# Indexer scores of the sparse-attention layer: key layout and per-head-pair matmuls

A Trainium2 kernel in Tile, reviewed for correctness before it was run.

## The reference

~~~python
import math
import jax
import jax.numpy as jnp
from jax import lax
import numpy as np
D_MODEL = 2048
BATCH = 1
SEQ = 256
DEPTH = 2
MEM_LEN = 256
EPS = 1e-6
ROPE_THETA = 10000.0
POOL_WINDOWS = (2, 4, 8, 16)
POOL_GROUPS = len(POOL_WINDOWS)
POOL_GC = D_MODEL // POOL_GROUPS
N_HEADS = 16
HEAD_DIM = D_MODEL // N_HEADS
IDX_HEADS = 16
IDX_DIM = 64
TOPK_MAX = 256
Q_BLOCK = 128
X_HEADS = 4
X_HEAD_DIM = 128
FFN_HIDDEN = ((8 * D_MODEL + 3 * 256 - 1) // (3 * 256)) * 256
ATTN_SPLITS = (N_HEADS * HEAD_DIM, HEAD_DIM, HEAD_DIM, IDX_HEADS * IDX_DIM, IDX_DIM, IDX_HEADS)
ATTN_IN = sum(ATTN_SPLITS)
N_POOL_LAYERS = (DEPTH + 1) // 2
N_ATTN_LAYERS = DEPTH // 2
kernel_name = 'hybrid_pool_dsa_memxattn_trunk'
def rms_norm(x, g):
    xf = x.astype(jnp.float32)
    y = xf * lax.rsqrt(jnp.mean(xf * xf, axis=-1, keepdims=True) + EPS)
    return (y * g.astype(jnp.float32)).astype(x.dtype)
def rope_tables(positions, dim):
    inv_freq = ROPE_THETA ** (-(jnp.arange(0, dim, 2, dtype=jnp.float32) / dim))
    ang = positions.astype(jnp.float32)[..., None] * inv_freq
    return jnp.cos(ang), jnp.sin(ang)
def apply_rope(x, cos, sin):
    xf = x.astype(jnp.float32)
    x1, x2 = jnp.split(xf, 2, axis=-1)
    out = jnp.concatenate([x1 * cos - x2 * sin, x2 * cos + x1 * sin], axis=-1)
    return out.astype(x.dtype)
def pool_mixer(h, w, scale):
    B, S, D = h.shape
    hg = h.reshape(B, S, POOL_GROUPS, POOL_GC).astype(jnp.float32)
    c = jnp.concatenate([jnp.zeros((B, 1, POOL_GROUPS, POOL_GC), jnp.float32),
                         jnp.cumsum(hg, axis=1)], axis=1)
    t = jnp.arange(S)
    means = []
    for g, win in enumerate(POOL_WINDOWS):
        lo = jnp.maximum(t + 1 - win, 0)
        cnt = (t + 1 - lo).astype(jnp.float32)
        means.append((c[:, 1:, g] - c[:, lo, g]) / cnt[None, :, None])
    diff = (jnp.stack(means, axis=2) - hg).astype(h.dtype)
    y = jnp.einsum('bsgc,gcd->bsgd', diff, w).reshape(B, S, D)
    return y * scale
def dsa_attention(h, w_in, w_out, cos_a, sin_a, cos_i, sin_i):
    B, S, _ = h.shape
    proj = h @ w_in
    bounds = list(np.cumsum(ATTN_SPLITS)[:-1])
    q, k, v, qi, ki, wi = jnp.split(proj, bounds, axis=-1)
    q = apply_rope(q.reshape(B, S, N_HEADS, HEAD_DIM), cos_a[:, :, None, :], sin_a[:, :, None, :])
    k = apply_rope(k, cos_a, sin_a)
    qi = apply_rope(qi.reshape(B, S, IDX_HEADS, IDX_DIM), cos_i[:, :, None, :], sin_i[:, :, None, :])
    ki = apply_rope(ki, cos_i, sin_i)
    wi = wi * (IDX_HEADS ** -0.5 * IDX_DIM ** -0.5)
    topk = min(TOPK_MAX, S // 4)
    n_blocks = S // Q_BLOCK
    key_pos = jnp.arange(S)
    att_scale = HEAD_DIM ** -0.5
    gather = jax.vmap(lambda src, ids: src[ids])
    def block(start):
        q_b = lax.dynamic_slice_in_dim(q, start, Q_BLOCK, axis=1)
        qi_b = lax.dynamic_slice_in_dim(qi, start, Q_BLOCK, axis=1)
        wi_b = lax.dynamic_slice_in_dim(wi, start, Q_BLOCK, axis=1)
        q_pos = start + jnp.arange(Q_BLOCK)
        causal = key_pos[None, :] <= q_pos[:, None]
        rel = jax.nn.relu(jnp.einsum('bqhd,bsd->bqhs', qi_b, ki))
        iscore = jnp.einsum('bqh,bqhs->bqs', wi_b, rel).astype(jnp.float32)
        iscore = jnp.where(causal[None], iscore, -jnp.inf)
        _, idx = lax.top_k(iscore, topk)
        valid = idx <= q_pos[None, :, None]
        k_sel = gather(k, idx)
        v_sel = gather(v, idx)
        logits = jnp.einsum('bqhd,bqkd->bqhk', q_b, k_sel).astype(jnp.float32) * att_scale
        logits = jnp.where(valid[:, :, None, :], logits, -jnp.inf)
        p = jax.nn.softmax(logits, axis=-1).astype(v_sel.dtype)
        return jnp.einsum('bqhk,bqkd->bqhd', p, v_sel)
    out = lax.map(block, jnp.arange(n_blocks) * Q_BLOCK)
    out = jnp.moveaxis(out, 0, 1).reshape(B, S, N_HEADS * HEAD_DIM)
    return out @ w_out
def memory_cross_attention(h, memn, w_q, w_kv, w_o):
    B, S, _ = h.shape
    M = memn.shape[1]
    q = (h @ w_q).reshape(B, S, X_HEADS, X_HEAD_DIM)
    kv = (memn @ w_kv).reshape(B, M, 2, X_HEADS, X_HEAD_DIM)
    k, v = kv[:, :, 0], kv[:, :, 1]
    logits = jnp.einsum('bshd,bmhd->bhsm', q, k).astype(jnp.float32) * (X_HEAD_DIM ** -0.5)
    p = jax.nn.softmax(logits, axis=-1).astype(v.dtype)
    out = jnp.einsum('bhsm,bmhd->bshd', p, v).reshape(B, S, X_HEADS * X_HEAD_DIM)
    return out @ w_o
def swiglu(h, w_in, w_out):
    g, u = jnp.split(h @ w_in, 2, axis=-1)
    return (jax.nn.silu(g) * u) @ w_out
def setup_inputs(seed: int = 0) -> dict:
    key = jax.random.key(seed)
    ks = jax.random.split(key, 17)
    def nrm(k, shape, fan_in):
        return jax.random.normal(k, shape, jnp.float32) * (fan_in ** -0.5)
    def gain(k, shape):
        return 1.0 + 0.02 * jax.random.normal(k, shape, jnp.float32)
    x = jax.random.normal(ks[0], (BATCH, SEQ, D_MODEL), jnp.float32)
    mem = jax.random.normal(ks[1], (BATCH, MEM_LEN, D_MODEL), jnp.float32)
    positions = (jax.random.randint(ks[2], (BATCH, 1), 0, 1024, dtype=jnp.int32)
                 + jnp.arange(SEQ, dtype=jnp.int32)[None, :])
    return {
        'x': x,
        'mem': mem,
        'positions': positions,
        'norm_mix': gain(ks[3], (DEPTH, D_MODEL)),
        'norm_xattn': gain(ks[4], (DEPTH, D_MODEL)),
        'norm_ffn': gain(ks[5], (DEPTH, D_MODEL)),
        'norm_memory': gain(ks[6], (D_MODEL,)),
        'norm_final': gain(ks[7], (D_MODEL,)),
        'pool_w': nrm(ks[8], (N_POOL_LAYERS, POOL_GROUPS, POOL_GC, POOL_GC), POOL_GC),
        'pool_scale': 1.0 + 0.1 * jax.random.normal(ks[9], (N_POOL_LAYERS, D_MODEL), jnp.float32),
        'attn_w_in': nrm(ks[10], (N_ATTN_LAYERS, D_MODEL, ATTN_IN), D_MODEL),
        'attn_w_out': nrm(ks[11], (N_ATTN_LAYERS, N_HEADS * HEAD_DIM, D_MODEL), N_HEADS * HEAD_DIM),
        'xattn_w_q': nrm(ks[12], (DEPTH, D_MODEL, X_HEADS * X_HEAD_DIM), D_MODEL),
        'xattn_w_kv': nrm(ks[13], (DEPTH, D_MODEL, 2 * X_HEADS * X_HEAD_DIM), D_MODEL),
        'xattn_w_o': nrm(ks[14], (DEPTH, X_HEADS * X_HEAD_DIM, D_MODEL), X_HEADS * X_HEAD_DIM),
        'ffn_w_in': nrm(ks[15], (DEPTH, D_MODEL, 2 * FFN_HIDDEN), D_MODEL),
        'ffn_w_out': nrm(ks[16], (DEPTH, FFN_HIDDEN, D_MODEL), FFN_HIDDEN),
    }
def reference(x, mem, positions, norm_mix, norm_xattn, norm_ffn, norm_memory, norm_final,
              pool_w, pool_scale, attn_w_in, attn_w_out, xattn_w_q, xattn_w_kv, xattn_w_o,
              ffn_w_in, ffn_w_out):
    cos_a, sin_a = rope_tables(positions, HEAD_DIM)
    cos_i, sin_i = rope_tables(positions, IDX_DIM)
    memn = rms_norm(mem, norm_memory)
    ia = 0
    ib = 0
    for i in range(DEPTH):
        h = rms_norm(x, norm_mix[i])
        if i % 2 == 0:
            x = x + pool_mixer(h, pool_w[ia], pool_scale[ia])
            ia += 1
        else:
            x = x + dsa_attention(h, attn_w_in[ib], attn_w_out[ib], cos_a, sin_a, cos_i, sin_i)
            ib += 1
        x = x + memory_cross_attention(rms_norm(x, norm_xattn[i]), memn,
                                       xattn_w_q[i], xattn_w_kv[i], xattn_w_o[i])
        x = x + swiglu(rms_norm(x, norm_ffn[i]), ffn_w_in[i], ffn_w_out[i])
    return rms_norm(x, norm_final)
_drawn_inputs = setup_inputs
def setup_inputs(seed=0):
    import zlib
    import numpy as np
    out = dict(_drawn_inputs(seed))
    spreads = {}
    factors = {'norm_xattn': 7.795, 'norm_memory': 6.175, 'norm_final': 7.967, 'norm_ffn': 3.412}
    for name, (base, spread) in spreads.items():
        noise = np.random.default_rng([zlib.crc32(name.encode()), seed]).standard_normal(out[name].shape)
        drawn = base * np.exp(spread * noise) if base else spread * noise
        out[name] = jnp.asarray(drawn.astype(out[name].dtype))
    for name, factor in factors.items():
        out[name] = (out[name] * factor).astype(out[name].dtype)
    return out
~~~

## The kernel before

This version passed the check below.

Parts that the change does not touch are left out, as marked.

~~~python
import math
from collections import deque
from contextlib import ExitStack
import numpy as np
import concourse.bass as bass
import concourse.tile as tile
from concourse import mybir
from concourse._compat import with_exitstack
from concourse.masks import make_identity
F32 = mybir.dt.float32
F32R = mybir.dt.float32r
I32 = mybir.dt.int32
BF16 = mybir.dt.bfloat16
AF = mybir.ActivationFunctionType
ALU = mybir.AluOpType
AX = mybir.AxisListType
P = 128
D = 2048
S = 256
KT = D // P
NHEAD = 16
HD = 128
IH = 16
ID = 64
XH = 4
FH = 5632
HT = FH // 512
SEVEN = (3, 5)
SEVEN_OUT = (3, 5, 11, 13, 18)
PAIRS_FIRST, SEVEN_FIRST, PAIRS = (0, 1, 2, 4, 3, 5, 6, 7), (3,), tuple(range(8))
EPS = 1e-6
TOPK = 64
KVI = 336
GROUPS = ((0, 4), (4, 8), (8, 11))
AO_ORDER = [(n, j) for j in range(4) for n in range(2)] + [(n, j) for n in (2, 3) for j in range(4)]
WINDOWS = (2, 4, 8, 16)
MASKED = -3.0e38
TAKEN = -3.4e38
NINF = -1.0e30
TPI = (6.28125, 0.0019340515136718750, 1.2556656679e-06)
MIX_FIRST, MIX_SPREAD = 13, 22
X_SCORES, X_SPREAD, X_MIX, X_MIX_LAST = (2, 1), (7, 5, 4, 4), 2, 5
MEM_ROW, SQ_X = 24, 12
WARM = 15
NORM_CHUNK, NORM_POOL = (2, 3, 5), (2, 0)
RAW_BUFS, W_BUFS, BIG_BUFS, TMP_BUFS = 3, 8, 10, 7
W_SHORT = 6
W_TILES = 2
@with_exitstack
def trunk_kernel(ctx: ExitStack, tc: tile.TileContext, a: dict, out: bass.AP):
    ctx.enter_context(tc.manual_schedule())
    nc = tc.nc
    V, A, T = nc.vector, nc.scalar, nc.tensor
    const = ctx.enter_context(tc.tile_pool(name="const", bufs=1))
    wpool = ctx.enter_context(tc.tile_pool(name="wpool", bufs=RAW_BUFS))
    big = ctx.enter_context(tc.tile_pool(name="big", bufs=BIG_BUFS))
    work = ctx.enter_context(tc.tile_pool(name="work", bufs=2))
    small = ctx.enter_context(tc.tile_pool(name="small", bufs=4))
    psum = ctx.enter_context(tc.tile_pool(name="psum", bufs=2, space=bass.MemoryType.PSUM))
    def acc_tile():
        return psum.tile([P, 512], F32, tag="acc", name="acc", bufs=4)
    def tp_tile():
        return psum.tile([P, 512], F32, tag="tp", name="tp", bufs=2)
    def sm_tile():
        return psum.tile([P, 512], F32, tag="sm", name="sm", bufs=2)
    def tmp(n=512):
        return work.tile([P, 512], F32, tag="tmp", name="tmp", bufs=TMP_BUFS)[:, :n]
    def big_tile(dt=F32R, shape=(P, 4, 512)):
        return big.tile(list(shape), dt, tag="big", name="big")
# ... lines 70 to 111 left out
    UNIT = 1024
    def load_first(c):
        if 0 not in raws:
            t = wpool.tile([P, 2048], F32, tag="raw", name="raw", bufs=RAW_BUFS)
            raws[0] = (t, 2048)
            state["load"] = 1
        c = slice(c * 512, (c + 1) * 512)
        nc.sync.dma_start(raws[0][0][:, c], pieces[0][1][:, c])
    def load_to(n):
        while state["load"] < min(n, len(pieces)):
            i = state["load"]
            w = pieces[i][1].shape[1]
            t = wpool.tile([P, 2048], F32, tag="raw", name="raw", bufs=RAW_BUFS)
# ... lines 125 to 127 left out
    def w_tile(name):
        state["held"] += 1
        return wpool.tile([P, 2048], F32R, tag="w", name=name, bufs=W_BUFS)
    def high(dst, src):
        A.activation(dst, src, AF.Copy)
    def low(dst, src, hi):
        V.tensor_tensor(dst, src, hi.bitcast(F32), op=ALU.subtract)
    def split_plain(i, t, w):
        n = UNIT if i else 512
        def unit(c, first):
# ... lines 138 to 143 left out
            return 2 if first else 0, act, dve
        return [unit(slice(c, min(c + n, w)), c == 0) for c in range(0, w, n)]
    def split_seven(i, t):
        r = t.rearrange("p (s c) -> p s c", s=4)
        p = {}
        own = (slice(0, 1024), slice(1536, 2048))
        outer = lambda v: v.rearrange("p (s c) -> p s c", s=4)[:, 0:4:3, :]
        def a0():
# ... lines 152 to 199 left out
    def w_get(key, ahead=0):
        i = state["cur"] + ahead
        assert pieces[i][0] == key, (pieces[i][0], key)
        while state["split"] <= i:
            split_unit(True)
        return parts[i]
    def w_done(tiles=2):
# ... lines 207 to 230 left out
    gains = const.tile([P, 6, KT], F32, name="gains")
# ... lines 232 to 245 left out
    x = const.tile([P, 2, D], F32, name="x")
# ... lines 247 to 250 left out
    cst = const.tile([P, 96 + S], F32, name="cst")
    pos = const.tile([P, 2], I32, name="pos")
    gain1 = const.tile([P, KT], F32, name="gain1")
# ... lines 254 to 265 left out
    ident = const.tile([P, P], F32, name="ident")
    make_identity(nc, ident)
    ones = tmp(P)
    nc.gpsimd.memset(ones, 1.0)
    A.activation(cst[:, 0:1], ident[:, 0:1], AF.Copy)
    idle = tp_tile()
    for _ in range(WARM):
        T.matmul(idle[:, 0:P], lhsT=ident, rhs=ident, start=True, stop=True)
    def gain(i, kt):
        return gain1[:, kt:kt + 1] if i is None else gains[:, i, kt:kt + 1]
    def sumsq(dst, src, on_v=False):
# ... lines 277 to 281 left out
        junk = work.tile([P, 512], BF16, tag="junk", name="junk", bufs=1)
        A.activation(junk[:, :src.shape[-1]], src, AF.Square, accum_out=dst)
    def rstd_of(sums, E=V, dst=None):
        n = len(sums)
        s = small.tile([P, 5, n], F32, tag="rs", name="rs")
# ... lines 287 to 311 left out
    def split_psum(dst_h, dst_l, src):
        A.activation(dst_h, src, AF.Copy)
        V.tensor_tensor(dst_l, src, dst_h.bitcast(F32), op=ALU.subtract)
    def split_pair(dst, src2, kt0, gi):
        h = [(dst[:, (kt0 + u) % 4, 0:S], dst[:, (kt0 + u) % 4, S:2 * S], src2[:, u * S:(u + 1) * S], gain(gi, kt0 + u))
             for u in range(2)]
        for dst_h, _, src, g in h:
            A.activation(dst_h, src, AF.Copy, scale=g)
        for dst_h, dst_l, src, g in h:
            V.scalar_tensor_tensor(dst_l, src, g, dst_h.bitcast(F32), op0=ALU.mult, op1=ALU.subtract)
    def transpose_pair(dst, src_of, kt0, gi):
        tp = tp_tile()
        for u in range(2):
            for t in range(2):
                T.transpose(tp[:, (2 * u + t) * P:(2 * u + t + 1) * P], src_of(kt0 + u, t), ident)
        split_pair(dst, tp, kt0, gi)
        return tp
    def scaled(tp, kt0, gi):
        f = tmp()
        for u in range(2):
            A.activation(f[:, u * S:(u + 1) * S], tp[:, u * S:(u + 1) * S], AF.Copy, scale=gain(gi, kt0 + u))
        return f
    def combine(f):
        s = work.tile([P, 1024], F32R, tag="sums", name="sums", bufs=4)
# ... lines 336 to 378 left out
    def evac_T(dst, acc):
        t = tmp(S)
        A.activation(t, acc[:, S:2 * S], AF.Copy)
        V.tensor_tensor(dst, acc[:, 0:S], t, op=ALU.add)
    class Normed:
        def __init__(self, name, gi, seven=()):
            self.name, self.gi, self.seven = name, gi, seven
            self.tiles, self.sums = {}, {}
            self.ss = small.tile([P, 2, 4], F32, tag="ss", name="ss")
        def chunk(self, n, later=0):
            def pair(u):
                if u == 0:
                    self.tiles[n] = big_tile()
                kt0 = 4 * n + 2 * u
                tp = transpose_pair(self.tiles[n], lambda kt, t: x[:, t, kt * P:(kt + 1) * P], kt0, self.gi)
                if kt0 // 2 in self.seven:
                    f = scaled(tp, kt0, self.gi)
                    def first():
                        self.sums[kt0 // 2], then = combine(f)
# ... lines 398 to 402 left out
            if n == 3 and self.seven:
                later += 5
            job(lambda: pair(0), NORM_CHUNK[0] + later)
            job(lambda: pair(1), NORM_CHUNK[1] + later, (self.name, n))
            if n == 3:
                job(self.finish, NORM_CHUNK[2] + later, (self.name, "rstd"))
# ... lines 409 to 423 left out
    ssm = small.tile([P, 2, 4], F32, tag="ss", name="ss")
    ssx = small.tile([P, 2, 4], F32, tag="ss", name="ss")
# ... lines 426 to 440 left out
    def mem_factors():
        mem_r["col"] = small.tile([P, 2], F32, tag="memr", name="memr", bufs=1)
# ... lines 443 to 447 left out
    def mem_row():
        rb = tmp(S)
        ps = tp_tile()
        T.matmul(ps[:, 0:S], lhsT=ones, rhs=mem_r["diag"], start=True, stop=True)
        A.activation(rb, ps[:, 0:S], AF.Copy)
        mem_r["row"] = rb
    def band_factors():
# ... lines 455 to 465 left out
    def v_done(L, acc):
        for t in range(2):
            A.activation(vm[L][:, t, :], acc[t], AF.Copy, scale=mem_r["col"][:, t:t + 1])
        w_done()
        hook()
# ... lines 471 to 489 left out
    for j in range(4):
# ... lines 491 to 499 left out
        if j == 2:
            load_rest()
            state["skew"] = True
        w_done()
        hook()
    diffs = {}
    def diff_pair(g, u):
        def fn():
            if u == 0:
                diffs[g] = big_tile()
            tp = tp_tile()
            for v in range(2):
                kt = 4 * g + 2 * u + v
                o = tp[:, v * S:(v + 1) * S]
                x0, x1 = (x[:, t, kt * P:(kt + 1) * P] for t in range(2))
                T.matmul(o[:, 0:P + 16], lhsT=x0, rhs=band0[:, g, :], start=True, stop=False, skip_group_check=True)
                T.matmul(o[:, P:S], lhsT=x1, rhs=band1[:, g, :], start=False, stop=True, skip_group_check=True)
            split_pair(diffs[g], tp, 4 * g + 2 * u, G_MIX0)
        return fn
    def diff_get(g):
# ... lines 520 to 538 left out
    XSC = HD ** -0.5
    def cross(L, xn, nxt):
# ... lines 541 to 543 left out
        def scores(h):
            def fn():
                lg = sm_tile()
                for t in range(2):
                    T.matmul(lg[:, t * S:(t + 1) * S], lhsT=qT[h][:, t * P:(t + 1) * P], rhs=kT[L][:, h, :],
                             start=True, stop=True)
                r = xn.get_rstd()
                if "srs" not in st:
                    st["srs"] = small.tile([P, 2], F32, tag="srs", name="srs")
                    V.tensor_scalar(st["srs"], r, XSC, None, op0=ALU.mult)
                srs = st["srs"]
                mx = small.tile([P, 4, 2], F32, tag="mx", name="mx")
# ... lines 556 to 566 left out
        def spread(h):
            def fn():
                pr = st.pop(("pr", h))
                tp = tp_tile()
                for m in range(2):
                    for t in range(2):
                        T.transpose(tp[:, m * S + t * P:m * S + (t + 1) * P], pr[:, t, m * P:(m + 1) * P], ident)
                pT = tmp().rearrange("p (t s) -> p t s", t=2)
                A.activation(pT, tp.rearrange("p (m s) -> p m s", m=2), AF.Copy)
                st["pT", h] = pT
            return fn
# ... lines 578 to 631 left out
    def ffn(L, xn, nxt, between=()):
        hs = {}
        sums = {}
        def three(acc, xh, xl, wh, wl, first, last):
            T.matmul(acc, lhsT=xh, rhs=wh, start=first, stop=False)
            T.matmul(acc, lhsT=xh, rhs=wl, start=False, stop=False)
            T.matmul(acc, lhsT=xl, rhs=wh, start=False, stop=last)
        c = lambda i: slice(i * 512, (i + 1) * 512)
        def blocks(keys, operand, mid, done, t_major=0):
            acc = [acc_tile() for _ in range(4)]
# ... lines 642 to 656 left out
            def seven(i, w):
                if not m:
                    while jobs:
                        run_job()
                    m.update({1: sm_tile(), 5: sm_tile(), 6: tp_tile(), 7: tp_tile()})
                xt, k0, s = operand(i)
                first, last = i == seven_at[0], i == seven_at[-1]
                def a_(t, u):
                    return xt[:, k0 + u, t * P:(t + 1) * P], xt[:, k0 + u, S + t * P:S + (t + 1) * P]
                def s_(j):
                    return s[:, j * P:(j + 1) * P], s[:, 512 + j * P:512 + (j + 1) * P]
                bh, bl, th, tl = (w[n] for n in ("bh", "bl", "th", "tl"))
                three(acc[1], *s_(0), bh[:, c(3)], bl[:, c(3)], False, False)
                three(acc[0], *a_(0, 1), bh[:, c(0)], bl[:, c(0)], False, False)
                hook()
                three(m[1], *a_(0, 0), bh[:, c(1)], bl[:, c(1)], first, last)
                state["held"] -= W_TILES
                three(acc[2], *a_(1, 1), th[:, c(0)], tl[:, c(0)], False, False)
                hook()
                for j, (p, si) in enumerate(((5, 2), (7, 3), (6, 1))):
                    three(m[p], *s_(si), th[:, c(j + 1)], tl[:, c(j + 1)], first, last)
                    if j == 1:
                        hook()
                if last:
                    mid(m)
            n = len(keys) - t_major
            for i in range(n):
                (seven if i in seven_at else eight)(i, w_get(keys[i]))
                if i < len(keys) - 1:
                    w_done()
                    hook()
            for t in range(2 if t_major else 0):
                for i in range(n, len(keys)):
                    w = w_get(keys[i], i - n)
                    for f in range(2):
                        plain(i, w, f, t)
        def chunk_in(j):
            part = []
            def mid(m):
                v, u, e, d = (tmp() for _ in range(4))
                A.activation(v, m[1], AF.Copy)
                V.tensor_tensor(u, m[6], v, op=ALU.add)
                V.tensor_tensor(e, m[5], u, op=ALU.subtract)
                V.tensor_tensor(u, m[7], u, op=ALU.add)
                V.tensor_tensor(d, m[5], u, op=ALU.subtract)
                part.extend((v, e, u, d))
            pairs = PAIRS if j else PAIRS_FIRST
            def operand(i):
                kp = pairs[i]
                return xn(kp // 2), 2 * (kp % 2), xn.sums.get(kp)
            def done(f, t, acc):
                y = part[2 * t + f]
                V.tensor_tensor(y, acc, y, op=ALU.add)
                r = xn.get_rstd()[:, t:t + 1]
                if f == 0:
                    A.activation(y, y, AF.Silu, scale=r)
                else:
                    V.scalar_tensor_tensor(y, y, r, part[2 * t], op0=ALU.mult, op1=ALU.mult)
            blocks([("fi", L, j, kp) for kp in pairs], operand, mid, done)
            h = (part[1], part[3])
            late = []
            def spread(u):
                def fn():
                    if u == 0:
                        hs[j] = big_tile()
                    tp = tp_tile()
                    for v in range(2):
                        for t in range(2):
                            T.transpose(tp[:, (2 * v + t) * P:(2 * v + t + 1) * P],
                                        h[t][:, (2 * u + v) * P:(2 * u + v + 1) * P], ident)
                    src = tp.rearrange("p (k s) -> p k s", k=2)
                    split_psum(hs[j][:, 2 * u:2 * u + 2, 0:S], hs[j][:, 2 * u:2 * u + 2, S:2 * S], src)
                    if 2 * j + u in SEVEN_OUT:
                        f = tmp()
                        A.activation(f, tp, AF.Copy)
                        def first():
                            sums[2 * j + u], then = combine(f)
                            late.append(then)
                        late.append(first)
                return fn
            job(spread(0), 4)
            job(spread(1), 1, ("h", L, j))
            for _ in range(2 * len({2 * j, 2 * j + 1} & set(SEVEN_OUT))):
                job(lambda: late.pop(0)(), 1)
            w_done()
            hook()
        def chunk_out(n, t0, t1, last):
            def xc(f, t):
                return x[:, t, (2 * n + f) * 512:(2 * n + f + 1) * 512]
            def mid(m):
                v, u = tmp(), tmp()
                A.activation(v, m[1], AF.Copy)
                V.tensor_tensor(u, m[6], v, op=ALU.add)
                V.tensor_tensor(xc(0, 0), xc(0, 0), v, op=ALU.add)
                for f in range(2):
                    V.tensor_tensor(xc(1, f), m[5], xc(1, f), op=ALU.add)
                    V.tensor_tensor(xc(1, f), xc(1, f), u, op=ALU.subtract)
                    if f == 0:
                        V.tensor_tensor(u, m[7], u, op=ALU.add)
                V.tensor_tensor(xc(0, 1), xc(0, 1), u, op=ALU.add)
                for fn in between[n:n + 1] if last else ():
                    job(fn, 1)
            def operand(i):
                kp = 2 * t0 + i
                need(("h", L, kp // 2))
                return hs[kp // 2], 2 * (kp % 2), sums.get(kp)
            end = last and n == 1 and isinstance(nxt, Final)
            def done(f, t, acc):
                V.tensor_tensor(xc(f, t), acc, xc(f, t), op=ALU.add)
                if end:
                    nxt.half(2 * n + f, t)
            blocks([("fo", L, n, kp) for kp in range(2 * t0, 2 * t1)], operand, mid, done, 3 if end else 0)
            if end:
                return
            w_done()
            if last:
                nxt.chunk(2 * n)
                nxt.chunk(2 * n + 1)
            hook()
        for gi, (t0, t1) in enumerate(GROUPS):
            last = gi == len(GROUPS) - 1
            state["cap"] = W_BUFS
            for j in range(t0 + (gi > 0), t1 + (not last)):
                chunk_in(j)
            for n in range(2):
                chunk_out(n, t0, t1, last)
        state["cap"] = W_SHORT
    rot = {}
    def tables():
        k = []
        return [lambda: k.append(angles()), lambda: spread_tables(k[0])]
    def angles():
        ang, kk = (tmp(384).rearrange("p (c t f) -> p c t f", c=2, t=2) for _ in range(2))
        posf = small.tile([P, 2], F32, tag="posf", name="posf")
        V.tensor_copy(posf, pos)
        for t in range(2):
            for c in range(2):
                V.tensor_scalar(ang[:, c, t, :], inv, posf[:, t:t + 1], None, op0=ALU.mult)
        V.tensor_scalar(kk[:, 0], ang[:, 0], 1.0 / (2 * math.pi), None, op0=ALU.mult)
        V.tensor_scalar(kk[:, 1], ang[:, 1], 1.0 / (2 * math.pi), 0.25, op0=ALU.mult, op1=ALU.add)
        magic = 1.5 * 2.0 ** 23
        V.tensor_scalar(kk, kk, magic, None, op0=ALU.add)
        V.tensor_scalar(kk, kk, magic, None, op0=ALU.subtract)
        af, kf = ang.rearrange("p c t f -> p (c t f)"), kk.rearrange("p c t f -> p (c t f)")
        for c in TPI:
            V.scalar_tensor_tensor(af, kf, -c, af, op0=ALU.mult, op1=ALU.add)
        V.tensor_scalar(ang[:, 1], ang[:, 1], math.pi / 2, None, op0=ALU.add)
        lim = 3.1415925
        V.tensor_scalar(af, af, lim, -lim, op0=ALU.min, op1=ALU.max)
        A.activation(kf, af, AF.Sin)
        return kk
    def spread_tables(kk):
        r = big_tile(F32, (P, 2048))
        rot["tab"], rot["rtab"] = (r[:, i * 768:(i + 1) * 768].rearrange("p (t f) -> p t f", t=2) for i in range(2))
        rot["va"] = r[:, 1536:1792].rearrange("p (t f) -> p t f", t=2)
        rot["kTa"] = r[:, 1792:2048]
        tab = rot["tab"]
        sn, cs = kk[:, 0], kk[:, 1]
        for b0, n, f0 in ((0, 64, 0), (256, 32, 64)):
            f = slice(f0, f0 + n)
            V.tensor_copy(tab[:, :, b0:b0 + n], cs[:, :, f])
            V.tensor_copy(tab[:, :, b0 + n:b0 + 2 * n], cs[:, :, f])
            V.tensor_scalar(tab[:, :, b0 + 2 * n:b0 + 3 * n], sn[:, :, f], -1.0, None, op0=ALU.mult)
            V.tensor_copy(tab[:, :, b0 + 3 * n:b0 + 4 * n], sn[:, :, f])
    ASC = HD ** -0.5
    def rope(dst, src, t, nh, d, rtab):
        c0 = 0 if d == HD else 256
        hf = d // 2
        C = rtab[:, t, c0:c0 + d]
        Sn = rtab[:, t, c0 + d:c0 + 2 * d]
        s3 = src.rearrange("p (h f) -> p h f", h=nh)
        d3 = dst.rearrange("p (h f) -> p h f", h=nh)
        t2 = tmp(nh * d)
        t3 = t2.rearrange("p (h f) -> p h f", h=nh)
        V.tensor_tensor(d3, s3, C[:, None, :].to_broadcast([P, nh, d]), op=ALU.mult)
        V.tensor_tensor(t3[:, :, 0:hf], s3[:, :, hf:d], Sn[:, None, 0:hf].to_broadcast([P, nh, hf]), op=ALU.mult)
        V.tensor_tensor(t3[:, :, hf:d], s3[:, :, 0:hf], Sn[:, None, hf:d].to_broadcast([P, nh, hf]), op=ALU.mult)
        V.tensor_tensor(dst, dst, t2, op=ALU.add)
    def sparse(xn, nxt):
        tab, rtab, va, kTa = (rot[n] for n in ("tab", "rtab", "va", "kTa"))
        st = {}
        acc = gemm([("kvi", pc) for pc in range(4)], xn, "kvi", KVI)
        r = xn.get_rstd()
        wi = small.tile([P, 2, IH], F32, tag="wi", name="wi", bufs=1)
        aux = big_tile(F32, (P, 2048))
        kiT = aux[:, 0:2 * S].rearrange("p (s f) -> p s f", s=2)
        V.memset(aux[:, 0:2 * S], 0.0)
        kr = tmp().rearrange("p (t s) -> p t s", t=2)
        for t in range(2):
            rt = r[:, t:t + 1]
            V.tensor_scalar(rtab[:, t, :], tab[:, t, :], rt, None, op0=ALU.mult)
            rope(kr[:, t, 0:128], acc[t][:, 0:128], t, 1, HD, rtab)
            rope(kr[:, t, 128:192], acc[t][:, 256:320], t, 1, ID, rtab)
            V.tensor_copy(kr[:, t, 192:256], kr[:, t, 128:192])
            A.activation(va[:, t, :], acc[t][:, 128:256], AF.Copy, scale=rt)
            V.tensor_scalar(wi[:, t, :], acc[t][:, 320:336], rt, IH ** -0.5 * ID ** -0.5, op0=ALU.mult, op1=ALU.mult)
        w_done()
        def keys():
            tp = tp_tile()
            for t in range(2):
                T.transpose(tp[:, t * P:(t + 1) * P], kr[:, t, 0:128], ident)
                T.transpose(tp[:, S + t * P:S + (t + 1) * P], kr[:, t, 128:256], ident)
            A.activation(kTa, tp[:, 0:S], AF.Copy)
            for s in range(2):
                A.activation(kiT[s * 64:(s + 1) * 64, s, :], tp[s * 64:(s + 1) * 64, S:2 * S], AF.Copy)
        job(keys, 4, "keys")
        hook()
        qiT = big_tile(F32, (P, 8, S))
        qT = [big_tile(F32, (P, 8, S)) for _ in range(2)]
        def to_T(dst, q0, src, key):
            for i in range(0, 4, 2):
                def fn(i=i):
                    tp = tp_tile()
                    for v in range(2):
                        for t in range(2):
                            T.transpose(tp[:, v * S + t * P:v * S + (t + 1) * P],
                                        src[t][:, (i + v) * P:(i + v + 1) * P], ident)
                    A.activation(dst[:, q0 + i:q0 + i + 2, :], tp.rearrange("p (k s) -> p k s", k=2), AF.Copy)
                job(fn, 5, key if i == 2 else None)
        sc = [aux[:, (t + 2) * S:(t + 2) * S + (t + 1) * P] for t in range(2)]
        bias = [aux[:, (t + 4) * S:(t + 4) * S + (t + 1) * P] for t in range(2)]
        def index(pair, t):
            def fn():
                n = (t + 1) * P
                lg = sm_tile()
                rl = tmp().rearrange("p (t s) -> p t s", t=2)
                lg2 = lg[:, :2 * n].rearrange("p (s f) -> p s f", s=2)
                T.matmul(lg2, lhsT=qiT[:, pair, t * P:(t + 1) * P], rhs=kiT[:, :, 0:n], start=True, stop=True)
                A.activation(rl[:, :, 0:n], lg2, AF.Relu)
                for s in range(2):
                    h = 2 * pair + s
                    V.scalar_tensor_tensor(sc[t], rl[:, s, 0:n], wi[:, t, h:h + 1],
                                           tri[:, S - n:S] if h == 0 else sc[t], op0=ALU.mult, op1=ALU.add)
            return fn
        def top():
            m8 = [small.tile([P, 8], F32, tag="m8", name="m8") for _ in range(2)]
            for t in range(2):
                V.max(m8[t], sc[t])
            for t in range(2):
                V.match_replace(sc[t], m8[t], sc[t], TAKEN)
        def pick():
            for t in range(2):
                V.tensor_scalar(bias[t], sc[t], (MASKED + TAKEN) / 2, NINF, op0=ALU.is_gt, op1=ALU.mult)
            for t in range(2):
                V.tensor_tensor(bias[t], bias[t], tri[:, S - (t + 1) * P:S], op=ALU.add)
        for n in range(2):
            acc = gemm([("qi", n, pc) for pc in range(4)], xn, "qi")
            qr = []
            for t in range(2):
                q = tmp()
                rope(q, acc[t], t, 8, ID, rtab)
                qr.append(q)
            w_done()
            to_T(qiT, 4 * n, qr, ("qiT", n))
            for pair in range(4 * n, 4 * n + 4):
                for t in range(2):
                    job(index(pair, t), 1)
            hook()
        job(lambda: side.extend([top] * (TOPK // 8) + [pick]), 0, "indexed")
        os = {}
        def scores(h):
            while side:
                side.popleft()()
            lg = sm_tile()
            q = qT[h // 8][:, h % 8, :]
            T.matmul(lg[:, 0:P], lhsT=q[:, 0:P], rhs=kTa[:, 0:P], start=True, stop=True)
            T.matmul(lg[:, P:P + S], lhsT=q[:, P:S], rhs=kTa, start=True, stop=True)
            mx = small.tile([P, 4, 2], F32, tag="mx", name="mx")
            pr = tmp(384)
            cols = (slice(0, P), slice(P, P + S))
            for t in range(2):
                V.tensor_tensor_reduce(out=pr[:, cols[t]], in0=lg[:, cols[t]], in1=bias[t], scale=1.0, scalar=-3.0e38,
                                       op0=ALU.add, op1=ALU.max, accum_out=mx[:, 0, t:t + 1])
            V.tensor_scalar(mx[:, 1, :], mx[:, 0, :], -ASC, None, op0=ALU.mult)
            for t in range(2):
                A.activation(pr[:, cols[t]], pr[:, cols[t]], AF.Exp, bias=mx[:, 1, t:t + 1], scale=ASC,
                             accum_out=mx[:, 2, t:t + 1])
            V.reciprocal(mx[:, 3, :], mx[:, 2, :])
            for t in range(2):
                V.tensor_scalar(pr[:, cols[t]], pr[:, cols[t]], mx[:, 3, t:t + 1], None, op0=ALU.mult)
            st["pr", h] = pr
        def spread(h):
            pr = st.pop(("pr", h))
            tp = tp_tile()
            for i in range(3):
                T.transpose(tp[:, i * P:(i + 1) * P], pr[:, i * P:(i + 1) * P], ident)
            pT = tmp(384)
            A.activation(pT, tp[:, 0:384], AF.Copy)
            st["pT", h] = pT
        def mix(h):
            pT = st.pop(("pT", h))
            ov = sm_tile()
            T.matmul(ov[:, 0:S], lhsT=va[:, 0, :], rhs=pT[:, 0:S], start=True, stop=False)
            T.matmul(ov[:, P:S], lhsT=va[:, 1, :], rhs=pT[:, S:S + P], start=False, stop=True)
            if h % 4 == 0:
                os[h // 4] = big_tile()
            split_psum(os[h // 4][:, h % 4, 0:S], os[h // 4][:, h % 4, S:2 * S], ov[:, 0:S])
        for n in range(4):
            acc = gemm([("q", n, pc) for pc in range(4)], xn, "q")
            if n:
                need(("qT", n - 1))
            qr = []
            for t in range(2):
                q = tmp()
                rope(q, acc[t], t, 4, HD, rtab)
                qr.append(q)
            w_done()
            to_T(qT[n // 2], 4 * (n % 2), qr, ("qT", n))
            for h in range(4 * n, 4 * n + 4 + 2 * (n == 3)):
                if h < NHEAD:
                    job(lambda h=h: scores(h), MIX_FIRST if h == 0 else 1)
                if 1 <= h <= NHEAD:
                    job(lambda h=h: spread(h - 1), MIX_SPREAD if h == 1 else 1)
                if h >= 2:
                    job(lambda h=h: mix(h - 2), 1, ("os", (h - 2) // 4) if (h - 2) % 4 == 3 else None)
            hook()
        accs = {}
        for n, j in AO_ORDER:
            if j == 0:
                accs[n] = [acc_tile(), acc_tile()]
            wh, wl = w_get(("ao", n, j))
            need(("os", j))
            for k in range(4):
                mm6(accs[n], os[j], k, wh, wl, k * 512, 512, j == 0 and k == 0, j == 3 and k == 3)
                if k < 3:
                    hook()
            if j == 3:
                add_to_x(accs[n], n)
                nxt.chunk(n, -1 if n == 3 else 0)
            w_done()
            hook()
    class Final:
        def __init__(self):
            self.ss = small.tile([P, 2, 4], F32, tag="ss", name="ss")
            self.g = big_tile(F32, (P, 2048))
            nc.sync.dma_start(self.g, a["norm_final"].to_broadcast([P, D]))
        def half(self, n, t):
            c = slice(n * 512, (n + 1) * 512)
            sumsq(self.ss[:, t, n:n + 1], x[:, t, c])
            V.tensor_tensor(x[:, t, c], x[:, t, c], self.g[:, c], op=ALU.mult)
            if n < 3:
                return
            r = rstd_of([self.ss[:, t, :]])
            y = x[:, t, :]
            for c0, c1, e in ((0, 384, A), (768, 1408, V), (384, 768, A), (1408, 2048, V)):
                if e is A:
                    A.activation(y[:, c0:c1], y[:, c0:c1], AF.Copy, scale=r)
                else:
                    V.tensor_scalar(y[:, c0:c1], y[:, c0:c1], r, None, op0=ALU.mult)
                nc.sync.dma_start(out[t, :, c0:c1], y[:, c0:c1])
        def chunk(self, n):
            for t in range(2):
                self.half(n, t)
    f0 = Normed("f0", G_F[0], SEVEN)
    cross(0, xn, f0)
    m1 = Normed("m1", G_MIX1)
    ffn(0, f0, m1, tables())
    x1 = Normed("x1", G_X[1])
    sparse(m1, x1)
    f1 = Normed("f1", G_F[1], SEVEN)
    cross(1, x1, f1)
    ffn(1, f1, Final())
def _consts():
    inv = [np.power(np.float32(10000.0), -(np.arange(0, d, 2, dtype=np.float32) / np.float32(d))) for d in (HD, ID)]
    cst = np.zeros((P, 96 + S), np.float32)
    cst[:, :96] = np.concatenate(inv)
    q = np.arange(P)
    cst[:, 96 + P:] = np.where(q[None, :] <= q[:, None], 0.0, MASKED)
    band0, band1 = np.zeros((P, 4, P + 16), np.float32), np.zeros((P, 4, P), np.float32)
    t = np.arange(S)
    for g, w in enumerate(WINDOWS):
        lo = np.maximum(t + 1 - w, 0)
        m = ((t[:, None] >= lo[None, :]) & (t[:, None] <= t[None, :])) / (t + 1 - lo)[None, :] - np.eye(S)
        band0[:, g], band1[:, g] = m[:P, :P + 16], m[P:, P:]
    band = np.concatenate([band0.reshape(P, -1), band1.reshape(P, -1)], 1)
    return cst, band
def _rows(w, n):
    K, N = w.shape
    return w.reshape(K // 512, 4, P, n, N // n).transpose(3, 0, 2, 1, 4).reshape(n, K // 512, P, 4 * (N // n))
def _cols(w):
    return w.reshape(KT, P, 4, P).transpose(2, 1, 0, 3).reshape(4, P, KT * P)
def kernel(**inputs):
    import concourse.bacc as _bacc
    from concourse.bass_utils import run_bass_kernel_spmd as _run
    i = {k: np.asarray(v) for k, v in inputs.items()}
    col = lambda v: v.reshape(KT, P).T
    cst, band = _consts()
    win = i["attn_w_in"][0]
    fi = [w.reshape(8, 2, P, 2, HT, 512).transpose(4, 0, 2, 1, 3, 5).reshape(HT, 8, P, 4, 512)[:, :, :, [2, 0, 1, 3]]
          .reshape(HT, 8, P, 2048) for w in i["ffn_w_in"]]
    fo = [w.reshape(2 * HT, 2, P, 2, 2, 512).transpose(3, 0, 2, 1, 4, 5).reshape(2, 2 * HT, P, 4, 512)[:, :, :, [2, 0, 1, 3]]
          .reshape(2, 2 * HT, P, 2048) for w in i["ffn_w_out"]]
    arrays = {
        "x": i["x"].reshape(2, P, D),
        "mem": i["mem"].reshape(2, P, D),
        "memT": i["mem"].reshape(S, 2, 8, P).transpose(1, 3, 2, 0).reshape(2, P, 8 * S),
        "pos": i["positions"].reshape(2, P).T,
        "gains": np.stack([col(v) for v in (i["norm_mix"][0], i["norm_xattn"][0], i["norm_ffn"][0], i["norm_memory"],
                                            i["norm_xattn"][1], i["norm_ffn"][1])], 1),
        "gain1": col(i["norm_mix"][1]),
        "norm_final": i["norm_final"].reshape(1, D),
        "pool_scale": i["pool_scale"].reshape(1, D),
        "cst": cst,
        "band": band,
        "pool_w": i["pool_w"][0].reshape(4, 4, P, 512).transpose(0, 2, 1, 3).reshape(4, P, 2048),
        "xq": np.stack([_cols(w) for w in i["xattn_w_q"]]),
        "xk0": _rows(i["xattn_w_kv"][0][:, :512], 1)[0],
        "xk1": _cols(i["xattn_w_kv"][1][:, :512]),
        "xv": np.stack([_rows(w[:, 512:], 1)[0] for w in i["xattn_w_kv"]]),
        "xo": np.stack([_rows(w, 4)[:, 0] for w in i["xattn_w_o"]]),
        "fi": np.stack(fi),
        "fo": np.stack(fo),
        "kvi": _rows(np.concatenate([win[:, 2048:2304], win[:, 3328:3408]], 1), 1)[0],
# ... lines 1070 to 1075 left out
    aps = {k: nc.dram_tensor(f"in_{k}", v.shape, mybir.dt.from_np(v.dtype), kind="ExternalInput").ap()
           for k, v in arrays.items()}
    out = nc.dram_tensor("out_x", (2, P, D), F32, kind="ExternalOutput").ap()
# ... lines 1079 to 1083 left out
~~~

## The change

The indexer scores two 64-wide heads per step. Before, one matmul contracted all 128 partitions against a zero-padded, block-diagonal key tile, so half of the products were with zeros. The new version stores the transposed index keys once per partition half, without padding, and issues one 64-row matmul per head from the matching half of the query tile. This drops a memset and one activation, halves the streamed columns per matmul, and lets the two heads use separate row halves of the PE array.

~~~diff
--- before.py
+++ after.py
@@ -838,10 +838,9 @@
         acc = gemm([("kvi", pc) for pc in range(4)], xn, "kvi", KVI)
         r = xn.get_rstd()
         wi = small.tile([P, 2, IH], F32, tag="wi", name="wi", bufs=1)
         aux = big_tile(F32, (P, 2048))
-        kiT = aux[:, 0:2 * S].rearrange("p (s f) -> p s f", s=2)
-        V.memset(aux[:, 0:2 * S], 0.0)
+        kiT = aux[:, 0:S]
         kr = tmp().rearrange("p (t s) -> p t s", t=2)
         for t in range(2):
             rt = r[:, t:t + 1]
             V.tensor_scalar(rtab[:, t, :], tab[:, t, :], rt, None, op0=ALU.mult)
@@ -856,10 +855,9 @@
             for t in range(2):
                 T.transpose(tp[:, t * P:(t + 1) * P], kr[:, t, 0:128], ident)
                 T.transpose(tp[:, S + t * P:S + (t + 1) * P], kr[:, t, 128:256], ident)
             A.activation(kTa, tp[:, 0:S], AF.Copy)
-            for s in range(2):
-                A.activation(kiT[s * 64:(s + 1) * 64, s, :], tp[s * 64:(s + 1) * 64, S:2 * S], AF.Copy)
+            A.activation(kiT, tp[:, S:2 * S], AF.Copy)
         job(keys, 4, "keys")
         hook()
         qiT = big_tile(F32, (P, 8, S))
         qT = [big_tile(F32, (P, 8, S)) for _ in range(2)]
@@ -880,9 +878,12 @@
                 n = (t + 1) * P
                 lg = sm_tile()
                 rl = tmp().rearrange("p (t s) -> p t s", t=2)
                 lg2 = lg[:, :2 * n].rearrange("p (s f) -> p s f", s=2)
-                T.matmul(lg2, lhsT=qiT[:, pair, t * P:(t + 1) * P], rhs=kiT[:, :, 0:n], start=True, stop=True)
+                for s in range(2):
+                    rows = slice(s * 64, (s + 1) * 64)
+                    T.matmul(lg2[:, s, :], lhsT=qiT[rows, pair, t * P:(t + 1) * P], rhs=kiT[rows, 0:n],
+                             start=True, stop=True)
                 A.activation(rl[:, :, 0:n], lg2, AF.Relu)
                 for s in range(2):
                     h = 2 * pair + s
                     V.scalar_tensor_tensor(sc[t], rl[:, s, 0:n], wi[:, t, h:h + 1],
~~~

## The check

The check is the build for the chip, then a run in the instruction-level simulator with its race detector on. The run must end, and the outputs must be finite and agree with the reference within bounds. The ways it can end:

A. it passes
B. a data race: two accesses to the same memory (SBUF, PSUM or DRAM) that nothing orders, a PSUM bank conflict among them
C. a semaphore race: a wait that different increments can meet, or an increment or clear that is not ordered with a wait and can change what the wait sees
D. deadlock or hang: instructions wait on each other for ever, whether the build finds the cycle, the simulator stops, or the run times out
E. NaN or inf turns up in an output or on the way
F. wrong values: finite, but they differ from the reference by more than the check allows
G. a read of memory that was never written or still holds another tile's data, or an access out of bounds
H. the build refuses the kernel: no space, an operand or instruction that the hardware rules do not allow, or a check of the builder such as low-precision accumulation
I. the chip stops the program with an error

## The review, before the run

**Layout and values.** `kr[:, t, 128:192]` holds the rotated index key, and `V.tensor_copy(kr[:, t, 192:256], kr[:, t, 128:192])` repeats it. After the transpose, `tp[0:64, S:2*S]` and `tp[64:128, S:2*S]` both hold ki^T. The single `A.activation(kiT, tp[:, S:2 * S], AF.Copy)` therefore fills both halves of `kiT`. In `qiT`, rows 0–63 of a pair are head 2·pair and rows 64–127 are head 2·pair+1. `rows` picks the same half on both operands, so `lg2[:, s, :]` gets the right head. The products removed were exact zeros, so numerics are safe.

**Uninitialised reads.** All of `aux[:, 0:S]` is written by `keys`, and the matmuls read only `kiT[rows, 0:n]` with n = 128 or 256. The unused `aux[:, S:2*S]` is never read. `sc` (from column 512) and `bias` (from column 1024) do not overlap `kiT`. Safe.

**Slots.** Without the memset, `aux` is first written in the `keys` job rather than before it. That job is queued ahead of the `to_T` jobs that first write `qiT` and `qT`, so the order of first writes in tag "big" is unchanged. Around this point the live tiles are at most four normed chunks, the layer-1 `kT`/`vm` tile, the table tile, `aux`, `qiT` and two `qT`. That is at most 10 of `BIG_BUFS` = 10. No new wait appears.

**Order of producer and consumer.** `keys`, `to_T` and `index` go through one job queue in program order. The framework derives the ACT→PE edge on `kiT` and the PE→ACT edge on `lg`. No hand-written semaphores are involved.

**Written-bits.** Both matmuls use `start=True, stop=True` in one bank. The second clears the first's bits, not its data, and nothing accumulates afterwards. The cross-attention `scores` already issues two such groups into one `lg`. Safe.

**Operand legality.** Start partitions 0 and 64 are legal row-tile positions. K = 64, M = 128 and N ≤ 256 fit. All operands are fp32, and the two outputs total at most 512 columns, one bank.

**PSUM bank of `lg`.** This is the place that deserves the least trust. `sm_tile()` is `[P, 512]` fp32, exactly one 2 KiB bank. For t = 1, head 0 writes columns 0–255 and head 1 writes columns 256–511 of that bank, both on all 128 partitions. For t = 0 the ranges are 0–127 and 128–255. Every pair shares the bank and all four quadrants.

The old code had one matmul here. The other paired matmuls in the visible code contract all 128 rows, so each occupies every row group and follows the one before it. The new pair differs: `slice(0, 64)` is the upper two row groups and `slice(64, 128)` the lower two. The Trainium skill ("TensorE: Matmul & The Clock Gate") says tiles in different row groups run concurrently, starting about 4 ns apart. N = 256 streams for over 100 ns per pass even at 2.4 GHz, so the two output streams overlap almost wholly.

The Trainium skill ("PSUM — Partial Sum Buffer") says different row tiles may not access one PSUM bank at the same time, and that software must keep them apart. It reports an error from four fp32 columns per matmul; here there are 128 or 256. Disjoint columns do not help, because the conflict is over the bank.

Could something order them? Both are on TensorE, with no read between them and no overlapping bytes. In-order issue does not stop the overlap. The only rescue is a wait added automatically for same-bank pairs. That protection is described for a PE write against another engine, and nothing in the code requests one between two matmuls. The hazard recurs in all 16 `index` jobs (8 pairs × 2 query tiles). Separate banks per head would remove it.

The remaining doubt is whether the detector models row-tile concurrency or treats one engine's matmuls as serial. In the latter case the values are right and the run passes.

Chances: A 0.38, B 0.50, C 0.01, D 0.02, E 0.01, F 0.02, G 0.01, H 0.03, I 0.02.

Forecast: B.

## The result

The version failed with a data race.

~~~text
PsumBankConflict: PSUM bank conflict (core 0): PE WRITE(sm_7387) and the earlier PE WRITE(sm_7387) both use PSUM bank 6, partitions 0-31, and nothing orders them: the earlier instruction is PE instruction #4354 and engine PE is only synchronized with PE instructions through #4337. PSUM collision: two Tensor Engine matmuls from different row tiles (stationary operands at SBUF partitions 0 and 64, tiling mode 64x128) write the same PSUM bank quadrant (partitions 0-127 and 0-127) without ordering. The PE array runs different row tiles of one tiling mode concurrently; on trn2 this is NRT error 1004 (PSUM_COLLISION) at 4 or more fp32 columns per matmul and silently wrong sums at 1-2 columns. Order the two with a semaphore wait, or put them on different banks. (neuron-cc's scheduler fences such pairs, in a pass concourse does not run; Tile serializes the accesses to each PSUM bank.)
Prior Instruction I-7389 :  PE Matmult wait:S[Activation_49]>=636 out=[dt.float32@sm_7387_set:[[512, 128], [1, 128]]] in=[dt.float32@big_7133_set:[[2048, 64], [1, 128]], dt.float32@big_7166_set:[[2048, 64], [1, 128]]] start_tensor_calc=True stop_tensor_calc=True tile_size=(64, 128) tile_position=(0, 0) 
Current Instruction I-7390 :  PE Matmult out=[dt.float32@sm_7387_set+128:[[512, 128], [1, 128]]] in=[dt.float32@big_7133_set+131072:[[2048, 64], [1, 128]], dt.float32@big_7166_set+131072:[[2048, 64], [1, 128]]] start_tensor_calc=True stop_tensor_calc=True tile_size=(64, 128) tile_position=(64, 0)  update:S[PE_49]+=8
~~~

## The repair

A later version passed the same check. Against the failing version:

~~~diff
--- before.py
+++ after.py
@@ -867,33 +867,34 @@
                     tp = tp_tile()
                     for v in range(2):
                         for t in range(2):
                             T.transpose(tp[:, v * S + t * P:v * S + (t + 1) * P],
                                         src[t][:, (i + v) * P:(i + v + 1) * P], ident)
                     A.activation(dst[:, q0 + i:q0 + i + 2, :], tp.rearrange("p (k s) -> p k s", k=2), AF.Copy)
                 job(fn, 5, key if i == 2 else None)
         sc = [aux[:, (t + 2) * S:(t + 2) * S + (t + 1) * P] for t in range(2)]
         bias = [aux[:, (t + 4) * S:(t + 4) * S + (t + 1) * P] for t in range(2)]
-        def index(pair, t):
+        def index(pair):
             def fn():
-                n = (t + 1) * P
-                lg = sm_tile()
-                rl = tmp().rearrange("p (t s) -> p t s", t=2)
-                lg2 = lg[:, :2 * n].rearrange("p (s f) -> p s f", s=2)
-                for s in range(2):
-                    rows = slice(s * 64, (s + 1) * 64)
-                    T.matmul(lg2[:, s, :], lhsT=qiT[rows, pair, t * P:(t + 1) * P], rhs=kiT[rows, 0:n],
-                             start=True, stop=True)
-                A.activation(rl[:, :, 0:n], lg2, AF.Relu)
+                lg = [sm_tile() for _ in range(2)]
+                cols = (slice(0, P), slice(P, P + S))
+                for t in range(2):
+                    for s in range(2):
+                        rows = slice(s * 64, (s + 1) * 64)
+                        T.matmul(lg[s][:, cols[t]], lhsT=qiT[rows, pair, t * P:(t + 1) * P],
+                                 rhs=kiT[rows, 0:(t + 1) * P], start=True, stop=True)
                 for s in range(2):
                     h = 2 * pair + s
-                    V.scalar_tensor_tensor(sc[t], rl[:, s, 0:n], wi[:, t, h:h + 1],
-                                           tri[:, S - n:S] if h == 0 else sc[t], op0=ALU.mult, op1=ALU.add)
+                    rl = tmp(384)
+                    A.activation(rl, lg[s][:, 0:384], AF.Relu)
+                    for t in range(2):
+                        V.scalar_tensor_tensor(sc[t], rl[:, cols[t]], wi[:, t, h:h + 1],
+                                               tri[:, P - t * P:S] if h == 0 else sc[t], op0=ALU.mult, op1=ALU.add)
             return fn
         def top():
             m8 = [small.tile([P, 8], F32, tag="m8", name="m8") for _ in range(2)]
             for t in range(2):
                 V.max(m8[t], sc[t])
             for t in range(2):
                 V.match_replace(sc[t], m8[t], sc[t], TAKEN)
         def pick():
             for t in range(2):
@@ -904,20 +905,19 @@
             acc = gemm([("qi", n, pc) for pc in range(4)], xn, "qi")
             qr = []
             for t in range(2):
                 q = tmp()
                 rope(q, acc[t], t, 8, ID, rtab)
                 qr.append(q)
             w_done()
             to_T(qiT, 4 * n, qr, ("qiT", n))
             for pair in range(4 * n, 4 * n + 4):
-                for t in range(2):
-                    job(index(pair, t), 1)
+                job(index(pair), 2)
             hook()
         job(lambda: side.extend([top] * (TOPK // 8) + [pick]), 0, "indexed")
         os = {}
         def scores(h):
             while side:
                 side.popleft()()
             lg = sm_tile()
             q = qT[h // 8][:, h % 8, :]
             T.matmul(lg[:, 0:P], lhsT=q[:, 0:P], rhs=kTa[:, 0:P], start=True, stop=True)
~~~

## Why

**The fault.** The change replaced one 128-row matmul in `index` with two 64-row matmuls into the same tile:

`rows = slice(s * 64, (s + 1) * 64)`
`T.matmul(lg2[:, s, :], lhsT=qiT[rows, pair, t * P:(t + 1) * P], rhs=kiT[rows, 0:n],`

`lg` is a single `sm_tile()`, `[P, 512]` in fp32, which is 2 KiB per partition and exactly one PSUM bank. Head s = 0 takes its operands from partitions 0–63, and head s = 1 from partitions 64–127. They therefore run on two different row tiles of the PE array. Both write all 128 output partitions of that one bank.

**How the message comes about.** The prior instruction has `tile_size=(64, 128) tile_position=(0, 0)` and writes `sm_7387_set` from offset 0. The current one has `tile_position=(64, 0)` and writes the same tensor at `+128`. Its two input offsets of 131072 are 64 rows of 2048 elements.

The output width of 128 means n = 128, so t = 0. The prior instruction's two inputs carry no offset, which is pair 0, since each pair adds 256 elements to the `qiT` operand. This is the first `index` job, with s = 0 followed by s = 1.

The second matmul prints no wait at all. The report says PE is synchronized with its own instructions only through #4337, and the earlier matmul is #4354. The column ranges are disjoint, but the conflict is over the bank and quadrant, so that does not help.

The old matmul contracted all 128 rows and wrote both heads in one instruction, so no second row tile existed.

**The repair.** The lines that cure it are `lg = [sm_tile() for _ in range(2)]` and the output `lg[s][:, cols[t]]`. Head s now owns one bank, and in that job only row tile s writes it. The sequence per job is:

- t = 0: head 0 into `lg[0]`, head 1 into `lg[1]`
- t = 1: head 0 into `lg[0]`, head 1 into `lg[1]`

Within one bank the two writes come from the same row tile, so they do not run as concurrent tiles. Writes from different row tiles go to different banks. This removes the collision itself and does not merely quiet the detector. The two heads can still overlap in the array.

The second `start=True` in a bank clears written-bits, not the data of the first 128 columns.

**Lines that only follow from the new layout.** `index(pair)` takes both query tiles, and a head's 128 + 256 = 384 columns fit one bank of 512. One Relu per head over `tmp(384)` keeps two activations per pair. `tri[:, P - t * P:S]` gives the same slices as the old `tri[:, S - n:S]`: 128:256 for t = 0 and 0:256 for t = 1. `job(index(pair), 2)` replaces two jobs queued with the argument 1.

A smaller repair would keep `index(pair, t)` and only give each head its own `sm_tile()`, with one Relu per head (not run).

**Not settled.** The tool text ends with "Tile serializes the accesses to each PSUM bank", yet no wait was emitted between these two. Nothing shown says why. The report covers only the first conflict. By the code the same pair stands in all 16 jobs, and no run shows the rest.

## On a chip

It would do harm: the Trainium skill ("PSUM — Partial Sum Buffer") records on trn2 that two TensorE writes from different row tiles of one tiling mode into one bank and quadrant raise error 1004 at four or more fp32 columns per matmul, and these write 128 or 256. The tool message states the same. This kernel was not run on a chip, and neither source says what the scores would hold at this width.

## The review in hindsight

The forecast was right and the cause was named exactly. The deciding step was to separate the new pair from the other paired matmuls: "the new pair differs: `slice(0, 64)` is the upper two row groups and `slice(64, 128)` the lower two". It then held the single-bank size of `sm_tile()` against the rule for row tiles, and it refused disjoint columns as a defence. It also proposed separate banks per head, which is what the repair does.

"That protection is described for a PE write against another engine" stands against the tool's closing remark that accesses to each bank are serialized. The conclusion held because the second matmul carries no wait, but the review could not show that from the code.

The written-bits line, "Safe", cited the cross-attention `scores` pair as precedent. Those matmuls contract all 128 rows, so the precedent covers the bits and says nothing about concurrency, a point the review itself makes further down.

## What to carry to other kernels

When a full-height matmul is split into matmuls on different partition ranges of the operands, each part can become a row tile of its own and may run at the same time as the others. Check which PSUM bank each part writes: disjoint columns of one bank are not enough, and program order on the PE is not an ordering here. The tool message names two remedies: different banks, or a semaphore wait between the writes. Before taking two matmuls that share a bank as a precedent, check which row tiles they use and what orders them.
